# A change to a kernel

A Trainium2 kernel in raw Bass. Each change is traced through the code before it is run; then its result is given, and at the end why.

## The inputs

From the reference program:

~~~python
D_MODEL = 1024
BATCH = 1
SEQ = 256
DEPTH = 2
HEAD_DIM = 64
ROPE_DIM = HEAD_DIM // 4
ROPE_THETA = 500000.0
NORM_EPS = 1e-6
NEG_INF = -1e30
FORCE_SCORE = 1e6
NSA_HEADS = 8
NSA_KV_GROUPS = 2
NSA_HPG = NSA_HEADS // NSA_KV_GROUPS
CMP_LEN = 32
CMP_STRIDE = 16
SLC_BLOCK = 64
SLC_TOPK = 16
WINDOW = 512
FOX_HEADS = 8
Q_BLOCK = 128
SLC_SUB = 32
NSA_Q = NSA_HEADS * HEAD_DIM
NSA_KV = NSA_KV_GROUPS * HEAD_DIM
NSA_GATES = 3 * NSA_HEADS
FOX_W = FOX_HEADS * HEAD_DIM
A_SPLITS = (NSA_Q, NSA_KV, NSA_KV, NSA_KV, NSA_KV, NSA_KV, NSA_KV, NSA_GATES, FOX_W, FOX_W, FOX_W, FOX_HEADS)
IN_A_WIDTH = sum(A_SPLITS)
MIX_A_WIDTH = NSA_Q + FOX_W
GLA_HEADS = 4
GLA_DK = D_MODEL // 2
GLA_DV = D_MODEL
GLA_DK_HEAD = GLA_DK // GLA_HEADS
GLA_DV_HEAD = GLA_DV // GLA_HEADS
GLA_RANK = 16
GLA_TAU = 16.0
GLA_CHUNK = 64
C_SPLITS = (GLA_DK, GLA_DK, GLA_DV, GLA_DV, GLA_RANK)
IN_C_WIDTH = sum(C_SPLITS)
D_FF = ((8 * D_MODEL // 3 + 127) // 128) * 128
N_EXPERTS = 8
TOP_K = 2
~~~

The reference program's inputs, by name, type and shape:

~~~text
x: float32 [1, 256, 1024]
a_norm: float32 [1, 1024]
a_w_in: float32 [1, 1024, 2848]
a_q_norm: float32 [1, 64]
a_k_norm: float32 [1, 64]
a_pe_k: float32 [1, 32, 64]
a_pe_v: float32 [1, 32, 64]
a_cmp_k_w1: float32 [1, 2048, 64]
a_cmp_k_w2: float32 [1, 64, 64]
a_cmp_v_w1: float32 [1, 2048, 64]
a_cmp_v_w2: float32 [1, 64, 64]
a_gate_bias: float32 [1, 24]
a_fox_q_norm: float32 [1, 64]
a_fox_k_norm: float32 [1, 64]
a_fox_f_bias: float32 [1, 8]
a_w_out: float32 [1, 1024, 1024]
f_norm: float32 [1, 1024]
f_w_gate: float32 [1, 1024, 2816]
f_w_up: float32 [1, 1024, 2816]
f_w_down: float32 [1, 2816, 1024]
c_norm: float32 [1, 1024]
c_w_in: float32 [1, 1024, 3088]
c_w_a2: float32 [1, 16, 512]
c_b_a: float32 [1, 512]
c_o_norm: float32 [1, 256]
c_w_out: float32 [1, 1024, 1024]
m_norm: float32 [1, 1024]
m_router: float32 [1, 1024, 8]
m_w_gate: float32 [1, 8, 1024, 2816]
m_w_up: float32 [1, 8, 1024, 2816]
m_w_down: float32 [1, 8, 2816, 1024]
~~~

## The kernel

This version passes the check below. Parts that the changes do not touch are left out, as marked.

~~~python
from contextlib import ExitStack
import concourse.bass as bass
import numpy as np
from concourse import mybir
F32 = mybir.dt.float32
F32R = mybir.dt.float32r
BF16 = mybir.dt.bfloat16
I32 = mybir.dt.int32
U32 = mybir.dt.uint32
ALU = mybir.AluOpType
ACT = mybir.ActivationFunctionType
AX = mybir.AxisListType
P = 128
SEQ, DM = 256, 1024
NT = SEQ // P
NK = DM // P
HD = 64
# ... lines 18 to 25 left out
BLK = 512
# ... lines 27 to 29 left out
NE = 8
CAP = 128
TURN, GATHER = 4, 6
# ... lines 33 to 35 left out
GH = 4
# ... lines 37 to 45 left out
U_MOE = U_C_OUT + 2 * NK // UB
EXP_UNITS = NCH * CHUNK_UNITS
# ... lines 48 to 52 left out
C_ID, C_TRI, C_ONES, C_IOTA, C_LEV = 0, 128, 256, 384, 512
# ... lines 54 to 64 left out
R_NORM = 290
# ... lines 66 to 69 left out
R_END = R_PE + 2 * 16
# ... lines 71 to 115 left out
def trunk(nc, x_d, w_d, const_d, mask_d, small_d, comp_d, wa2_d, row_d, out_d):
    ctx = ExitStack()
    with ctx:
        def sb(name, shape, dt=F32):
            return ctx.enter_context(nc.sbuf_tensor(name, shape, dt))
# ... lines 121 to 126 left out
        hn = sb("hn", [P, NT, DM])
        hT_hi = sb("hT_hi", [P, NK, SEQ], F32R)
        hT_lo = sb("hT_lo", [P, NK, SEQ], F32R)
# ... lines 130 to 133 left out
        sml = sb("sml", [P, R_END])
        wa2 = sb("wa2", [32, 512])
        ss = sb("ss", [P, NT])
        rstd = sb("rstd", [P, NT])
        mhalf = sb("mhalf", [P, 32])
        esc = sb("esc", [P, 2, 512])
# ... lines 140 to 158 left out
        ident = cst[:, C_ID:C_ID + P]
        tri = cst[:, C_TRI:C_TRI + P]
        ones = cst[:, C_ONES:C_ONES + P]
        iota = cst[:, C_IOTA:C_IOTA + P]
        mident = msk[:, 1024:1024 + P]
        bank = [ctx.enter_context(nc.psum_tensor(f"bank{i}", [P, 512], F32)) for i in range(8)]
# ... lines 165 to 167 left out
        proj = [proj4[:, i, :, :] for i in (5, 0, 2, 3, 4, 1)]
# ... lines 169 to 230 left out
        arena_ctx.close()
        sg = sb("sg", [P, 2, CH])
# ... lines 233 to 252 stand in the diff
            assert tab_at[0] + n <= 600
            tab_at[0] += n
# ... lines 255 to 263 left out
        picked = cf(16).rearrange("p (t n) -> p t n", t=2)
        cur = cf(4).rearrange("p (w t) -> p w t", w=2)
        over = cf(2 * NE).rearrange("p (w n) -> p w n", w=2)
# ... lines 267 to 273 left out
        slot_token = cf(NE).bitcast(I32)
        token_id = cst[:, C_TOK:C_TOK + NT].bitcast(I32)
# ... lines 276 to 288 stand in the diff
        def turned_before(g):
            return sum(NT * NK if j in GAINED else NT * 2 for j in range(g))
        def gain_col(g, k):
            return R_ON + k % 2 if g == 4 else R_NORM + NK * GAINED[g] + k
        def turned_at(g, t, k):
            return turned_before(g) + (t * NK + k + 1 if g in GAINED else t * 2 + k // 4 + 1)
# ... lines 295 to 321 left out
        def _(sp):
# ... lines 323 to 328 left out
            sp.dma_start(sml[:, :], small_d[:, :]).then_inc(S["gain_in"], 16)
# ... lines 330 to 355 left out
            sp.wait_ge(S["route"], 1)
# ... lines 357 to 371 left out
        def _(pool):
            chain = [0]
            def link(ins):
                chain[0] += 1
                ins.then_inc(S["pool_chain"], 1)
                pool.wait_ge(S["pool_chain"], chain[0])
# ... lines 378 to 382 left out
            def norm(n):
                pool.wait_ge(S["ss"], NT * (n + 1))
                inv_root(rstd[:], ss[:], DM, NT, "rstd")
# ... lines 386 to 392 left out
            norm(1)
            norm(2)
# ... lines 395 to 403 stand in the diff
            nc.gpsimd.dma_start(table_d.rearrange("(p n) o -> p (n o)", p=P), tab_zero).then_inc(S["tables_zero"], 16)
            nc.gpsimd.dma_start(sums_d[Y_NONE:Y_NONE + 1, :], zero_row).then_inc(S["tables_zero"], 16)
# ... lines 406 to 410 left out
                                                 bass.IndirectOffsetOnAxis(table_at[:, 2 * w + t:2 * w + t + 1], 0),
                                                 token_id[:, t:t + 1], None).then_inc(S["table_out"], 16)
# ... lines 413 to 421 stand in the diff
                pool.wait_ge(S["xg_psum"], 2 * (n - 1))
                nc.gpsimd.indirect_dma_start(hn[:, n % 2, :], None, tokens_d[:, :],
# ... lines 424 to 434 left out
            for i in range(4):
                nc.gpsimd.indirect_dma_start(picks[:, i, :], None, sums_d[:, :],
# ... lines 437 to 439 left out
        def _(pe):
            mm = nc.tensor.matmul
# ... lines 442 to 456 left out
            def keep_busy(n, b):
                for _ in range(n):
                    mm(bank[b][:, :], mident, msk[:, 0:512], start=True, stop=True)
# ... lines 460 to 500 left out
            def in_group(cg):
                if cg >= 2:
                    pe.wait_ge(S["proj"], 2 * (cg - 1))
# ... lines 504 to 511 left out
            pe.wait_ge(S["proj"], 2)
            for v in range(2):
# ... lines 514 to 517 left out
                last.then_inc(S["kc_psum"], 1)
# ... lines 519 to 521 left out
            pe.wait_ge(S["blk"], 4)
# ... lines 523 to 787 left out
            pe.wait_ge(S["zb"], GH)
# ... lines 789 to 803 left out
            by_tile(U_C_IN, 5, (2, 3), None, (1, 4),
                    lambda: transposes(gm, 4, 0, lambda half: pe.wait_ge(S["mixed"], 2 * (half + 1))))
            by_tile(U_C_OUT, 0, C_OUT_BANKS[0], 4, (0, 4),
                    lambda: transposes(gm, 4, 1, lambda half: pe.wait_ge(S["mixed"], GH + 2 * (half + 1))))
# ... lines 808 to 810 left out
            keep_busy(3, 5)
            small_products(5, sw_router, bank[4][0:16, 0:SEQ]).then_inc(S["logitsT_psum"], 1)
            keep_busy(3, 5)
            pe.wait_ge(S["logitsT"], 1)
            for t in range(NT):
                last = mm(bank[4][:, SEQ + t * 8:SEQ + t * 8 + 8], hact[0:16, 0, t * P:(t + 1) * P],
                          cst[0:16, C_FOLD:C_FOLD + NE], start=True, stop=True)
            last.then_inc(S["logits"], 1)
            keep_busy(12, 5)
# ... lines 820 to 846 stand in the diff
                    if i < 2:
                        pe.wait_ge(S["ysb"], kth * 2 + half + 1)
                    mm(bank[DRAIN_BANKS[i]][:, :], combT[:, t, :], y_hi[:, half * BLK:(half + 1) * BLK],
                       start=True, stop=False)
                    mm(bank[DRAIN_BANKS[i]][:, :], combT[:, t, :], y_lo[:, half * BLK:(half + 1) * BLK],
                       start=False, stop=True).then_inc(S["scat"], 1)
            def expert(e, base, par, fresh=False, drain=False, second=False):
# ... lines 854 to 857 left out
                def m_gate_up(c, half):
                    w = split_unit(pos_g(c, half, fresh))
                    tokens = slice(par * P, (par + 1) * P)
                    for k in range(4 * half, 4 * half + 4):
                        last = mm3(bank[(par + c) % 2][:, :], hT_hi[:, k, tokens], hT_lo[:, k, tokens], *w(k % 4),
                                   k == 0, k == NK - 1)
                    last.then_inc(S["units_used"], 1)
                def m_hidden_T(c):
                    pe.wait_ge(S["m_hact"], e * NCH + (c + 1))
                    if c or not fresh:
                        pe.wait_ge(S["m_h2T"], e * NCH + c)
                    for j in range(2):
                        last = nc.tensor.transpose(bank[2][:, j * P:(j + 1) * P],
                                                   hact[:, (par + c) % 2, j * P:(j + 1) * P], ident)
                    last.then_inc(S["m_h2T_psum"], 1)
                def m_down(c):
                    w = split_unit(pos_d(c, drain))
                    pe.wait_ge(S["m_h2T"], e * NCH + (c + 1))
# ... lines 876 to 878 left out
                    for j in range(2):
                        for half in range(2):
                            last = mm3(bank[4 + half][:, :], h2_hi[:, (par + c) % 2, j * P:(j + 1) * P],
                                       h2_lo[:, (par + c) % 2, j * P:(j + 1) * P], *w(2 * j + half),
# ... lines 883 to 906 stand in the diff
                        half = c - GATHER - 1
                        pe.wait_ge(S[("rows_even", "rows_odd")[(e + 1) % 2]], 16 * ((e + 2) // 2))
                        turn_rows(half, (e + 1) % 2, (3, 7)[half])
                    if c >= 2 or not fresh:
                        m_down(c - 2)
                if drain:
                    m_hidden_T(NCH - 1)
                    m_down(NCH - 2)
                    m_down(NCH - 1)
# ... lines 916 to 926 stand in the diff
            with pe.Fori(NE, NE + OVER_ROUNDS) as e:
                with pe.If(n_over > e - NE):
                    expert(e, U_END, 0, fresh=True, drain=True, second=True)
        @block.scalar
        def _(act):
            A = nc.scalar.activation
            def norm(n, t):
# ... lines 934 to 939 left out
                A(hn[:, t, :], x[:, t, :], ACT.Square, accum_out=ss[:, t:t + 1]).then_inc(S["ss"], 1)
            def split(u):
# ... lines 942 to 944 left out
                nc.scalar.copy(whi[:, u % SPLIT, :, :], raw[:, u % RAW, :, :]).then_inc(S["w_hi"], 1)
            def turned(g, t):
                cols = slice(t * P, (t + 1) * P)
                for half in range(2):
                    src = bank[TURN_BANKS[g][t][half]]
                    act.wait_ge(S["hT_psum"], 4 * g + 2 * t + half + 1)
                    if g not in GAINED:
                        nc.scalar.copy(hT_hi[:, half * 4:half * 4 + 4, cols],
                                       src[:, :].rearrange("p (k n) -> p k n", k=4)).then_inc(S["hT_hi"], 1)
                        continue
                    for j in range(4):
                        k = half * 4 + j
                        gc = gain_col(g, k)
                        A(hT_hi[:, k, cols], src[:, j * P:(j + 1) * P], ACT.Copy, scale=sml[:, gc:gc + 1])\
                          .then_inc(S["hT_hi"], 1)
# ... lines 960 to 968 left out
            for parts, src in small_weights:
                nc.scalar.copy(parts[:, :, 0, :], src).then_inc(S["sw_hi"], 1)
            act.wait_ge(S["rstd"], 1)
            for cg in range(A_IN_CG):
# ... lines 973 to 975 left out
                for t in range(NT):
                    A(proj[cg][:, t, 0:w], bank[4 + 2 * (cg % 2) + t][:, 0:w], ACT.Copy, scale=rstd[:, t:t + 1])\
                      .then_inc(S["proj"], 1)
                if cg < A_IN_CG - 1:
                    split(2 * cg + 5)
                if cg == 2:
                    act.wait_ge(S["hid_in"], 1)
                    A(gel[0:HD, 1, 0:60], gel[0:HD, 2, 0:60], ACT.Tanh, scale=0.7978845608028654).then_inc(S["tanh"], 1)
                    act.wait_ge(S["gate_z"], 1)
                    A(gat, gat, ACT.Exp, scale=-1.0).then_inc(S["gate_e"], 1)
                    act.wait_ge(S["fox_z"], 1)
                    A(fz[:, 2, :], fz[:, 1, :], ACT.Exp, scale=-1.0).then_inc(S["act_chain"], 1)
                    act.wait_ge(S["act_chain"], 1)
                    A(fz[:, 3, :], fz[:, 2, :], ACT.Ln, bias=1.0).then_inc(S["fox_l"], 1)
# ... lines 990 to 995 left out
            A(sc, sc, ACT.Exp, scale=HD ** -0.5).then_inc(S["cmp_e"], 1)
# ... lines 997 to 1002 left out
            for u in range(AU):
# ... lines 1004 to 1008 left out
                for j in range(n):
                    last = A(pbuf[:, u % 2, j * kw:(j + 1) * kw], bank[SCORE_BANKS[u % 3]][:, j * kw:(j + 1) * kw], ACT.Exp,
                             scale=HD ** -0.5, bias=negm[:, seq_of(u), h0 + j:h0 + j + 1],
# ... lines 1012 to 1023 left out
            act.wait_ge(S["rstd"], 2)
            n_steps = len(steps)
            for i, (c, t) in enumerate(steps):
# ... lines 1027 to 1032 left out
                A(sg[:, i % 2, :], bank[i % 2][:, 0:CH], ACT.Silu, scale=rstd[:, t:t + 1]).then_inc(S["silu"], 1)
                if t and c < NCH - 1:
                    split(freed + 3)
                if i >= 1:
                    act.wait_ge(S["h2T_psum"], i)
                    nc.scalar.copy(h2_hi[:, (i - 1) % 2, :], bank[2][:, 0:CH]).then_inc(S["h2_hi"], 1)
# ... lines 1039 to 1042 left out
            nc.scalar.copy(h2_hi[:, (n_steps - 1) % 2, :], bank[2][:, 0:CH]).then_inc(S["h2_hi"], 1)
# ... lines 1044 to 1050 left out
            nc.scalar.copy(roots, bank[7][:, 0:SEQ]).then_inc(S["roots"], 1)
            split(U_C_IN + 3)
            act.wait_ge(S["z"], 1)
            for h in range(GH):
                A(gz.rearrange("p (t h n) -> p t h n", t=NT, h=GH)[:, :, h, :],
                  bank[4 + h // 2][:, h % 2 * SEQ:(h % 2 + 1) * SEQ].rearrange("p (t n) -> p t n", t=NT),
                  ACT.Identity, bias=sml[:, R_BA + h:R_BA + h + 1]).then_inc(S["zb"], 1)
            act.wait_ge(S["zb"], GH)
            A(ge, gz, ACT.Abs).then_inc(S["absz"], 1)
            act.wait_ge(S["absz"], 1)
            A(ge, ge, ACT.Exp, scale=-1.0).then_inc(S["act_chain"], 1)
            act.wait_ge(S["act_chain"], 2)
            A(ge, ge, ACT.Ln, bias=1.0).then_inc(S["soft"], 1)
            split(U_C_IN + 4)
            act.wait_ge(S["logd"], 1)
            A(ga, gz, ACT.Exp, scale=1.0 / 16.0).then_inc(S["decay"], 1)
            split(U_C_IN + 5)
            split(U_C_IN + 6)
            def vr(cg, only=None):
                half = cg % 2
                for t in range(NT) if only is None else (only,):
# ... lines 1072 to 1077 left out
                    A(dst, b[:, :], ACT.Copy if cg < 4 else ACT.Silu, scale=rstd[:, t:t + 1]).then_inc(S["gla_vr"], 1)
            def level_copy(l):
# ... lines 1080 to 1085 left out
                nc.scalar.copy(block_of(level_k(l), l - 1, 1), block_of(level_k(l - 1), l - 1, 1))                  .then_inc(S["lev_copy"], 1)
            def far_copy():
# ... lines 1088 to 1091 left out
                nc.scalar.copy(block_of(kfar, NLEV - 1, 1), block_of(level_k(NLEV - 1)[:, 0:512], NLEV - 1, 1))                  .then_inc(S["lev_copy"], 1)
# ... lines 1093 to 1117 left out
            nc.scalar.copy(far, bank[LEVEL_BANKS[NLEV]][:, :]).then_inc(S["far_sb"], 1)
# ... lines 1119 to 1128 left out
            split(U_MOE)
            turned(5, 0)
            norm(3, 0)
# ... lines 1132 to 1154 stand in the diff
                act.wait_ge(S["units_used"], U_MOE + (e + 1) * EXP_UNITS)
                if e:
                    act.wait_ge(S["y_stored"], 16 * e)
                for half in range(2):
                    nc.scalar.copy(ybuf[:, half * BLK:(half + 1) * BLK], bank[4 + half][:, :]).then_inc(S["y_out"], 1)
            def final_sums(e, used):
                act.wait_ge(S["units_used"], used)
                for half in range(2):
                    A(y_hi[:, half * BLK:(half + 1) * BLK], bank[4 + half][:, :], ACT.Copy, scale=gslot[:, 0:1])\
                      .then_inc(S["y_hi"], 1)
            def expert(e, base, par, loads, fresh=False, drain=False, second=False):
                def split_unit(pos):
# ... lines 1167 to 1171 left out
                                e * EXP_UNITS + (U_MOE + (max(pos - SPLIT + 1, 0) if second else pos - SPLIT + 1)))
                    nc.scalar.copy(whi[:, u % SPLIT, :, :], raw[:, u % RAW, :, :]).then_inc(S["w_hi"], 1)
                def hidden_turned(c):
# ... lines 1175 to 1183 stand in the diff
                    if c == 2 and not fresh:
                        store_sums(e - 1)
                    split_unit(pos_g(c, 0, fresh) + SPLIT)
                    act.wait_ge(S["units_used"], e * EXP_UNITS + (U_MOE + pos_g(c, 1, fresh) + 1))
                    A(sg[:, (par + c) % 2, :], bank[(par + c) % 2][:, 0:CH], ACT.Silu).then_inc(S["m_silu"], 1)
# ... lines 1189 to 1191 left out
                    if drain and c == TURN:
                        act.wait_ge(S["combT_psum"], e - NE + 2)
                        nc.scalar.copy(gslot[:, :], bank[6][:, 2 * P:2 * P + 1])
# ... lines 1195 to 1209 stand in the diff
            act.wait_ge(S["route"], 1)
            n_over = act.value_load(ovi[0:1, 0:1], min_val=0, max_val=OVER_ROUNDS)
            with act.Fori(NE, NE + OVER_ROUNDS) as e:
# ... lines 1213 to 1215 left out
        def _(dve):
            V = nc.vector
            chain = [0]
            def link(ins):
                chain[0] += 1
                ins.then_inc(S["dve_chain"], 1)
                dve.wait_ge(S["dve_chain"], chain[0])
            def bc(ap, axis, n):
                a = ap.unsqueeze(axis)
                shape = list(a.shape)
                shape[axis] = n
                return a.to_broadcast(shape)
            def split(u):
                dve.wait_ge(S["w_hi"], u + 1)
                V.tensor_tensor(wlo[:, u % SPLIT, :, :], raw[:, u % RAW, :, :], whi[:, u % SPLIT, :, :].bitcast(F32),
                                ALU.subtract).then_inc(S["w_lo"], 1)
            def turned(g, t):
                cols = slice(t * P, (t + 1) * P)
                for half in range(2):
                    src = bank[TURN_BANKS[g][t][half]]
                    if g not in GAINED:
                        at = (slice(None), slice(half * 4, half * 4 + 4), cols)
                        dve.wait_ge(S["hT_hi"], turned_at(g, t, half * 4))
                        V.tensor_tensor(hT_lo[at], src[:, :].rearrange("p (k n) -> p k n", k=4),
                                        hT_hi[at].bitcast(F32), ALU.subtract).then_inc(S["hT"], 1)
                        continue
                    dve.wait_ge(S["hT_hi"], turned_at(g, t, half * 4 + 3))
                    for j in range(4):
                        k = half * 4 + j
                        gc = gain_col(g, k)
# ... lines 1246 to 1288 left out
            for v in range(2):
                dve.wait_ge(S["kc_psum"], v + 1)
                src = bank[v][0:HD, :].rearrange("p (g n) -> p g n", g=NG)
                V.tensor_copy(kc2[0:HD, v, :, :], src).then_inc(S["kc"], 1)
                V.tensor_copy(kc2[HD:P, v, :, 0:SEQ - 1], src[:, :, 1:SEQ]).then_inc(S["kc"], 1)
            dve.wait_ge(S["kc"], 4)
            for v in range(2):
                for g in range(NG):
# ... lines 1297 to 1299 left out
                    V.tensor_tensor(blkT[:, v, 8:16, g, :], first[:, :, 1:NCMP + 1], bc(pe_[:, 8:16], 2, NCMP),
                                    ALU.add).then_inc(S["blk"], 1)
# ... lines 1302 to 1309 left out
            dve.wait_ge(S["proj"], 4)
            V.tensor_tensor(gat.rearrange("p (t n) -> p t n", t=NT), proj[1][:, :, 256:280],
                            bc(sml[:, R_GB:R_GB + 24], 1, NT), ALU.add).then_inc(S["gate_z"], 1)
# ... lines 1313 to 1324 left out
            V.tensor_tensor(uu, uu, xh, ALU.mult).then_inc(S["hid_in"], 1)
# ... lines 1326 to 1332 left out
            V.tensor_tensor(gel[0:HD, 3, 0:60], gel[0:HD, 1, 0:60], xh, ALU.mult).then_inc(S["gelu"], 1)
# ... lines 1334 to 1501 left out
            dve.wait_ge(S["zb"], GH)
            V.scalar_tensor_tensor(gz, gz, 0.0, ge, ALU.min, ALU.subtract).then_inc(S["logd"], 1)
# ... lines 1504 to 1506 left out
            def level_up(l):
# ... lines 1508 to 1516 left out
                if l == NLEV:
# ... lines 1518 to 1521 left out
                    V.tensor_tensor(block_of(kfar, l - 1, 0), block_of(level_k(l - 1)[:, 0:512], l - 1, 0),
                                    last[:, 0:GH, 1:2].to_broadcast([P, GH, 64]), ALU.mult).then_inc(S["lev"], 1)
# ... lines 1524 to 1531 left out
                V.tensor_tensor(total(l), pairs[:, :, 0], pairs[:, :, 1], ALU.mult).then_inc(S["dve_chain"], 1)
                chain[0] += 1
            def take_same():
                for t in range(NT):
                    dve.wait_ge(S["lev_psum"], t + 1)
                    V.tensor_tensor(att[:, t, :].rearrange("p (h n) -> p h n", h=GH),
                                    bank[4 + t][:, :].rearrange("p (h n) -> p h n", h=GH), bc(ident, 1, GH), ALU.mult)                     .then_inc(S["lev_taken"], 1)
            def take(l):
# ... lines 1540 to 1548 left out
                V.copy_predicated(dst, bc(mask, 1, NT * GH), src).then_inc(S["lev_taken"], 1)
            def mixed(t, heads_):
                dve.wait_ge(S["gla_rstd"], t + 1)
                for h in heads_:
# ... lines 1553 to 1555 left out
                    V.scalar_tensor_tensor(gm[:, t, h * 256:(h + 1) * 256], b[:, i % 2 * 256:(i % 2 + 1) * 256],
                                           ors[:, i:i + 1], gr[:, t, h * 256:(h + 1) * 256], ALU.mult, ALU.mult)                     .then_inc(S["mixed"], 1)
# ... lines 1558 to 1580 left out
            mixed(0, (0, 1))
            mixed(0, (2, 3))
            turned(4, 0)
            mixed(1, (0, 1))
            split(U_C_IN + 13)
            mixed(1, (2, 3))
# ... lines 1587 to 1592 left out
            residual(U_C_OUT, 1, 0, C_OUT_BANKS, 6)
            turned(5, 0)
            residual(U_C_OUT, 1, 1, C_OUT_BANKS, 6)
# ... lines 1596 to 1608 stand in the diff
                                     ALU.mult))
            for t in range(NT):
                link(V.max(mx[:, t, :], lg[:, t, :]))
                link(V.max_index(mxi[:, t, :], mx[:, t, :], lg[:, t, :]))
            link(V.tensor_copy(idf, mxi[:, :, :]))
            V.tensor_tensor(ee, mx[:, :, 1], mx[:, :, 0], ALU.subtract).then_inc(S["gap"], 1)
# ... lines 1615 to 1618 left out
            V.tensor_tensor(picked, oh[:, 0, :, :], oh[:, 1, :, :], ALU.add).then_inc(S["picked"], 1)
            def gates():
                dve.wait_ge(S["gap_exp"], 1)
                link(V.tensor_scalar(w12[:, :, 0], ee, 1.0, None, ALU.add))
                link(V.reciprocal(w12[:, :, 0], w12[:, :, 0]))
                link(V.tensor_tensor(w12[:, :, 1], w12[:, :, 0], ee, ALU.mult))
                link(V.memset(gate[:, :, :], 0.0))
                for t in range(NT):
# ... lines 1627 to 1640 stand in the diff
                link(V.tensor_tensor(osel, osel, bc(over[:, 0, :], 1, R), ALU.mult))
                for col in (slot, gate):
                    link(V.tensor_tensor(ovt, bc(col[:, :, 0:NE], 2, R), bc(osel, 1, NT), ALU.mult))
                    link(V.tensor_reduce(col[:, :, NE:NE + R], ovt, AX.X, ALU.add))
                link(V.tensor_scalar(slot[:, :, NE:NE + R], slot[:, :, NE:NE + R], -float(CAP), None, ALU.add))
                link(V.tensor_tensor(osel, osel, bc(iota[:, 0:NE], 1, R), ALU.mult))
                link(V.tensor_reduce(ovf[:, 1:1 + R], osel, AX.X, ALU.add))
                V.tensor_copy(ovi[:, :], ovf[0:1, :]).then_inc(S["route"], 1)
            def prepare(col, k, before_gates=None):
                V.tensor_copy(cur[:, 0, :].unsqueeze(2), slot[:, :, bass.ds(col, 1)]).then_inc(S["cur"], 1)
                dve.wait_ge(S["cur"], k * 2 + 1)
                V.tensor_scalar(disp[:, 0, :], iota, cur[:, 0, 0:1], None, ALU.is_equal)
                V.tensor_scalar(disp[:, 1, :], iota, cur[:, 0, 1:2], None, ALU.is_equal).then_inc(S["disp"], 1)
                if before_gates is not None:
                    before_gates()
                V.tensor_copy(cur[:, 1, :].unsqueeze(2), gate[:, :, bass.ds(col, 1)]).then_inc(S["cur"], 1)
            def positions():
# ... lines 1658 to 1660 left out
                link(V.tensor_tensor(spot, oh, bc(own, 1, 2), ALU.mult))
                link(V.tensor_reduce(four(rank_of), spot, AX.X, ALU.add))
                link(V.tensor_tensor(spot, oh, bc(bc(iota[:, 0:NE], 1, NT), 1, 2), ALU.mult))
                link(V.tensor_reduce(four(which), spot, AX.X, ALU.add))
                link(V.scalar_tensor_tensor(pos, rank_of, float(NE), which, ALU.mult, ALU.add))
                link(V.tensor_scalar(fits, rank_of, float(CAP), None, ALU.is_lt))
                dump = cst[:, C_DUMP:C_DUMP + 4]
                link(V.tensor_tensor(aim, pos, dump, ALU.subtract))
                link(V.tensor_tensor(aim, aim, fits, ALU.mult))
                V.tensor_tensor(table_at, aim, dump, ALU.add).then_inc(S["table_at"], 1)
                link(V.scalar_tensor_tensor(kept, which, float(NE - 1), fits, ALU.is_lt, ALU.mult))
                link(V.tensor_tensor(pos, pos, rank_of, ALU.subtract))
# ... lines 1673 to 1701 stand in the diff
            def sums_lower(kth):
                for half in range(2):
                    dve.wait_ge(S["y_hi"], kth * 2 + half + 1)
                    ys = slice(half * BLK, (half + 1) * BLK)
                    V.scalar_tensor_tensor(y_lo[:, ys], bank[4 + half][:, :], gslot[:, 0:1], y_hi[:, ys].bitcast(F32),
                                           ALU.mult, ALU.subtract).then_inc(S["ysb"], 1)
            def scattered(kth):
                for i in range(4):
                    t, half = i // 2, i % 2
                    dve.wait_ge(S["scat"], kth * 4 + i + 1)
                    xs = x[:, t, half * BLK:(half + 1) * BLK]
                    V.tensor_tensor(xs, xs, bank[DRAIN_BANKS[i]][:, :], ALU.add).then_inc(S["x_ready"], 1)
            def expert(e, base, par, fresh=False, drain=False, second=False):
                def split_unit(pos):
# ... lines 1716 to 1719 left out
                    V.tensor_tensor(wlo[:, u % SPLIT, :, :], raw[:, u % RAW, :, :],
                                    whi[:, u % SPLIT, :, :].bitcast(F32), ALU.subtract).then_inc(S["w_lo"], 1)
                def hidden_lower(c):
                    dve.wait_ge(S["m_h2_hi"], e * NCH + (c + 1))
                    V.tensor_tensor(h2_lo[:, (par + c) % 2, :], bank[2][:, 0:CH],
                                    h2_hi[:, (par + c) % 2, :].bitcast(F32), ALU.subtract).then_inc(S["m_h2T"], 1)
# ... lines 1726 to 1733 stand in the diff
                    split_unit(pos_g(c, 0, fresh) + SPLIT)
                    dve.wait_ge(S["m_silu"], e * NCH + (c + 1))
                    V.tensor_tensor(hact[:, (par + c) % 2, :], sg[:, (par + c) % 2, :],
                                    bank[(par + c) % 2][:, CH:2 * CH], ALU.mult).then_inc(S["m_hact"], 1)
                    split_unit(pos_g(c, 1, fresh) + SPLIT)
                    if c or not fresh:
                        hidden_lower(c - 1)
# ... lines 1741 to 1755 stand in the diff
                    hidden_lower(NCH - 1)
# ... lines 1757 to 1767 stand in the diff
            dve.wait_ge(S["route"], 1)
            n_over = dve.value_load(ovi[0:1, 0:1], min_val=0, max_val=OVER_ROUNDS)
# ... lines 1770 to 1772 left out
def pack_blocks(w):
    rows, cols = w.shape
    n = -(-cols // BLK)
    out = np.zeros((n, rows // P, P, BLK), np.float32)
    for c in range(n):
        part = w[:, c * BLK:(c + 1) * BLK]
        out[c, :, :, :part.shape[1]] = part.reshape(rows // P, P, -1)
    return out.reshape(-1, P, BLK)
# ... lines 1781 to 1791 left out
def layout(inp):
# ... lines 1793 to 1795 left out
    qa, kc, vc, ksl, vsl, kwn, vwn, ga, qb, kb, vb, fb = np.split(w, cut, axis=1)
# ... lines 1797 to 1807 left out
    for e in range(NE):
        blocks = pack_ffn(a(inp["m_w_gate"])[0, e], a(inp["m_w_up"])[0, e], a(inp["m_w_down"])[0, e])
        units = blocks.reshape(NCH, CHUNK_UNITS, UB, P, BLK).transpose(0, 1, 3, 2, 4).reshape(NCH, CHUNK_UNITS, P, -1)
        at = U_MOE + e * EXP_UNITS
# ... lines 1812 to 1814 left out
    for at, name in ((R_QN, "a_q_norm"), (R_KN, "a_k_norm"), (R_FQ, "a_fox_q_norm"), (R_FK, "a_fox_k_norm"),
                     (R_GB, "a_gate_bias"), (R_FB, "a_fox_f_bias")):
# ... lines 1817 to 1830 left out
    return {"x": a(inp["x"])[0], "weights": stream, "constants": constants(), "masks": masks(), "small": small,
            "compress": comp, "w_a2": np.tile(a(inp["c_w_a2"])[0], (2, 1)),
            "norm_row": np.tile(a(inp["m_norm"])[0], (P, 1))}
# ... lines 1834 to 1854 left out
~~~

## The check

Each version is built for the chip and then run in the instruction-level simulator with its race detector on. The run must end, and the outputs must be finite and agree with the reference within bounds. A version can fail by a data race, a semaphore race, a deadlock, NaN or inf, wrong values, a read of memory that it has not written, or a refusal by the build. The simulator fills memory that was never written with NaN and refuses most reads of bytes that still belong to an earlier tile.

## Change 1, to the kernel above

~~~diff
--- before.py
+++ after.py
@@ -233,20 +233,19 @@
         hact = sb("hact", [P, 2, CH])
         h2_hi = sb("h2_hi", [P, 2, CH], F32R)
         h2_lo = sb("h2_lo", [P, 2, CH], F32R)
-        hn_hi = sb("hn_hi", [P, NT, DM], F32R)
-        hn_lo = sb("hn_lo", [P, NT, DM], F32R)
+        picks = sb("picks", [P, 4, DM])
+        hng = sb("hng", [P, NT, DM])
         y_hi = sb("y_hi", [P, DM], F32R)
         y_lo = sb("y_lo", [P, DM], F32R)
-        disp = sb("disp", [P, NT, P], F32R)
+        disp = sb("disp", [P, NT, P])
         combT = sb("combT", [P, NT, P], F32R)
         gslot = sb("gslot", [P, 1])
         ybuf = sb("ybuf", [P, DM])
-        picks = sb("picks", [P, 4, DM])
         mtab = sb("mtab", [P, 600])
         tokens_d = nc.dram_tensor("tokens", (SEQ, DM), F32, kind="Internal").ap()
         sums_d = nc.dram_tensor("sums", (Y_NONE + 1, DM), F32, kind="Internal").ap()
         table_d = nc.dram_tensor("table", (TABLE, 1), I32, kind="Internal").ap()
-        hng, norm_row, zero_row = picks[:, 0:NT, :], picks[:, 3, :], picks[0:1, 2, :]
+        norm_row, zero_row = picks[:, 3, :], picks[0:1, 2, :]
         tab_at = [0]
         def cf(n):
             a_ = mtab[:, tab_at[0]:tab_at[0] + n]
@@ -276,13 +275,13 @@
         NAMES = """x_in x_in1 ident_in gain_in const_in tile0 late_in w_hi w_lo units_used x_ready ss rstd root_diag roots_psum roots
             hT_psum hT_hi hT sw_hi sw_lo
             dve_chain act_chain pool_chain
-            hn_lo hn_hi y_hi xg_tmp xg_hi h2_hi m_h2_hi proj kc_psum kc blk hid hid_in tanh gelu cmp2
+            y_hi xg_hi h2_hi m_h2_hi proj kc_psum kc blk hid hid_in tanh gelu cmp2
             cmp2_sb kcmp_ss kcmp_rstd kcmp kcmpT_psum kcmpT vrep vbd head_ss head_rstd head_done gate_z
             gate_e fox_z fox_l fox_lf cum aug headT_psum headT foxT_psum foxT cmp_s cmp_d cmp_e cmp_p
             cmp_pT_psum cmp_pT cmp_o scores rowmax probs probsT_psum probsT pv o_done gu silu hact h2T_psum
             h2T a1 a1_sb z zb absz soft logd decay gla_qk gla_vr lev lev_copy lev_psum lev_taken far_sb gla_o gla_ss
-            gla_rstd mixed first_rows logitsT_psum logitsT logits gap gap_exp picked rank route disp
-            combT_psum combT rows_psum rows xg_psum xg cur m_silu m_hact m_h2T_psum m_h2T ysb scat out
+            gla_rstd mixed first_rows logitsT_psum logitsT logits gap gap_exp picked rank count route disp
+            combT_psum combT xg_psum xg cur m_silu m_hact m_h2T_psum m_h2T ysb scat out
             norm_row zeroed tables_zero hng tokens_out table_at table_out slot_token rows_even rows_odd y_out y_stored sums_at picks_in""".split()
         S = {n: sem(n) for n in NAMES}
         s_loaded = [sem(f"loaded{i}") for i in range(RAW)]
@@ -395,9 +394,12 @@
             for t in range(NT):
                 pool.wait_ge(S["gla_ss"], GH * (t + 1))
                 inv_root(ors[:, t * GH:(t + 1) * GH], oss[:, t * GH:(t + 1) * GH], 256, GH, "gla_rstd")
+            pool.wait_ge(S["mixed"], NT * GH)
+            nc.gpsimd.dma_start(norm_row, row_d[:, :]).then_inc(S["norm_row"], 16)
             norm(3)
-            pool.wait_ge(S["hn_hi"], NT)
-            nc.gpsimd.dma_start(norm_row, row_d[:, :]).then_inc(S["norm_row"], 16)
+            pool.wait_ge(S["hng"], NT)
+            for t in range(NT):
+                nc.gpsimd.dma_start(tokens_d[t * P:(t + 1) * P, :], hng[:, t, :]).then_inc(S["tokens_out"], 16)
             nc.gpsimd.memset(tab_zero, 0).then_inc(S["zeroed"], 1)
             nc.gpsimd.memset(zero_row, 0.0).then_inc(S["zeroed"], 1)
             pool.wait_ge(S["zeroed"], 2)
@@ -413,9 +415,6 @@
             pool.wait_ge(S["table_out"], 64)
             nc.gpsimd.dma_start(slot_token, table_d[0:NE * CAP, :].rearrange("(p e) o -> p (e o)", e=NE))\
               .then_inc(S["slot_token"], 16)
-            pool.wait_ge(S["hng"], NT)
-            for t in range(NT):
-                nc.gpsimd.dma_start(tokens_d[t * P:(t + 1) * P, :], hng[:, t, :]).then_inc(S["tokens_out"], 16)
             pool.wait_ge(S["tokens_out"], 16 * NT)
             pool.wait_ge(S["slot_token"], 16)
             def fetch_rows(n):
@@ -820,27 +819,24 @@
             pe.wait_ge(S["picked"], 1)
             mm(bank[1][:, 0:8], tri, picked[:, 0, :], start=True, stop=True)
             mm(bank[1][:, 8:16], ones, picked[:, 0, :], start=True, stop=False)
-            mm(bank[1][:, 8:16], tri, picked[:, 1, :], start=False, stop=True)
-            mm(bank[1][:, 16:24], ones, picked[:, 0, :], start=True, stop=False)
-            mm(bank[1][:, 16:24], ones, picked[:, 1, :], start=False, stop=True).then_inc(S["rank"], 1)
-            def gather_rows(j, k):
+            mm(bank[1][:, 8:16], tri, picked[:, 1, :], start=False, stop=True).then_inc(S["rank"], 1)
+            mm(bank[2][:, 0:8], ones, picked[:, 0, :], start=True, stop=False)
+            mm(bank[2][:, 0:8], ones, picked[:, 1, :], start=False, stop=True).then_inc(S["count"], 1)
+            def dispatch(k):
+                pe.wait_ge(S["hng"], NT)
                 pe.wait_ge(S["disp"], k + 1)
                 for half in range(2):
-                    c = slice(half * BLK, (half + 1) * BLK)
-                    for t in range(NT):
-                        mm(bank[6 + half][:, :], disp[:, t, :], hn_hi[:, t, c], start=(t == 0), stop=False)
-                        last = mm(bank[6 + half][:, :], disp[:, t, :], hn_lo[:, t, c], start=False, stop=(t == NT - 1))
-                    last.then_inc(S["rows_psum"], 1)
+                    for j in range(4):
+                        c = slice((half * 4 + j) * P, (half * 4 + j + 1) * P)
+                        for t in range(NT):
+                            last = mm(bank[(3, 7)[half]][:, j * P:(j + 1) * P], hng[:, t, c], disp[:, t, :],
+                                      start=(t == 0), stop=(t == NT - 1))
+                    last.then_inc(S["xg_psum"], 1)
             def turn_rows(half, rows, b):
                 for j in range(4):
                     c = slice((half * 4 + j) * P, (half * 4 + j + 1) * P)
                     last = nc.tensor.transpose(bank[b][:, j * P:(j + 1) * P], hn[:, rows, c], ident)
                 last.then_inc(S["xg_psum"], 1)
-            def gather(j, half):
-                pe.wait_ge(S["rows"], j * 2 + half + 1)
-                if half:
-                    pe.wait_ge(S["xg_tmp"], j * 2 + 1)
-                turn_rows(half, 0, 3)
             def scatter(kth):
                 for i in range(4):
                     t, half = i // 2, i % 2
@@ -883,24 +879,23 @@
                                        first and j == 0, final and j == 1)
                     last.then_inc(S["units_used"], 1)
                 if second:
-                    gather_rows(e - NE + 1, e - NE + 2)
-                    gather(e - NE + 1, 0)
-                    gather(e - NE + 1, 1)
-                pe.wait_ge(S["xg"], (e + 1) * 2)
+                    dispatch(e - NE + 2)
                 for c in range(NCH):
                     if c >= 2 or not fresh:
                         pe.wait_ge(S["m_hact"], e * NCH + (c - 1))
-                    m_gate_up(c, 0)
-                    m_gate_up(c, 1)
+                    for half in range(2):
+                        if c == 0:
+                            pe.wait_ge(S["xg"], e * 2 + half + 1)
+                        m_gate_up(c, half)
                     if c or not fresh:
                         m_hidden_T(c - 1)
                     if drain and c == TURN:
                         pe.wait_ge(S["disp"], e - NE + 3)
                         pe.wait_ge(S["cur"], (e - NE + 2) * 2 + 2)
                         for t in range(NT):
-                            nc.tensor.transpose(bank[6][:, t * P:(t + 1) * P], disp[:, t, :].bitcast(F32), ident)
+                            nc.tensor.transpose(bank[6][:, t * P:(t + 1) * P], disp[:, t, :], ident)
                         for t in range(NT):
-                            last = mm(bank[6][:, 2 * P:2 * P + 1], disp[:, t, :].bitcast(F32), cur[:, 1, t:t + 1],
+                            last = mm(bank[6][:, 2 * P:2 * P + 1], disp[:, t, :], cur[:, 1, t:t + 1],
                                       start=(t == 0), stop=(t == NT - 1))
                         last.then_inc(S["combT_psum"], 1)
                     if not drain and c in (GATHER + 1, GATHER + 2):
@@ -916,11 +911,7 @@
                     pe.wait_ge(S["combT"], e - NE + 2)
                     scatter(e - NE + 1)
             keep_busy(4, 5)
-            pe.wait_ge(S["hn_lo"], 2)
-            gather_rows(0, 0)
-            gather(0, 0)
-            gather(0, 1)
-            keep_busy(7, 5)
+            dispatch(0)
             for e in range(NE):
                 expert(e, U_MOE + e * EXP_UNITS, e % 2, fresh=(e == 0), drain=(e == NE - 1))
             n_over = pe.value_load(ovi[0:1, 0:1], min_val=0, max_val=OVER_ROUNDS)
@@ -1132,23 +1123,13 @@
             split(U_MOE + 1)
             turned(5, 1)
             norm(3, 1)
-            act.wait_ge(S["rstd"], 4)
-            for t in range(NT):
-                A(hn_hi[:, t, :], x[:, t, :], ACT.Copy, scale=rstd[:, t:t + 1]).then_inc(S["hn_hi"], 1)
+            act.wait_ge(S["logitsT_psum"], 1)
+            nc.scalar.copy(hact[0:16, 0, :], bank[4][0:16, 0:SEQ]).then_inc(S["logitsT"], 1)
             split(U_MOE + 2)
             act.wait_ge(S["gap"], 1)
             A(ee, ee, ACT.Exp).then_inc(S["gap_exp"], 1)
-            def gathered_rows(j):
-                for half in range(2):
-                    act.wait_ge(S["rows_psum"], j * 2 + half + 1)
-                    nc.scalar.copy(hn[:, 0, half * BLK:(half + 1) * BLK], bank[6 + half][:, :]).then_inc(S["rows"], 1)
-            def gathered(j, par, half):
-                act.wait_ge(S["xg_tmp"], j * 2 + half + 1)
-                nc.scalar.copy(hT_hi[:, half * 4:half * 4 + 4, par * P:(par + 1) * P],
-                               esc[:, half, :].rearrange("p (k n) -> p k n", k=4)).then_inc(S["xg_hi"], 1)
-            def fetched(n, half):
+            def fetched(n, par, half):
                 act.wait_ge(S["xg_psum"], n * 2 + half + 1)
-                par = n % 2
                 nc.scalar.copy(hT_hi[:, half * 4:half * 4 + 4, par * P:(par + 1) * P],
                                bank[(3, 7)[half]][:, :].rearrange("p (k n) -> p k n", k=4)).then_inc(S["xg_hi"], 1)
             def store_sums(e):
@@ -1175,9 +1156,8 @@
                     act.wait_ge(S["m_h2T_psum"], e * NCH + (c + 1))
                     nc.scalar.copy(h2_hi[:, (par + c) % 2, :], bank[2][:, 0:CH]).then_inc(S["m_h2_hi"], 1)
                 if second:
-                    gathered_rows(e - NE + 1)
-                    gathered(e - NE + 1, par, 0)
-                    gathered(e - NE + 1, par, 1)
+                    for half in range(2):
+                        fetched(e, par, half)
                     for pos in range(SPLIT):
                         split_unit(pos)
                 for c in range(NCH):
@@ -1195,15 +1175,14 @@
                         nc.scalar.copy(combT[:, :, :], bank[6][:, 0:2 * P].rearrange("p (t n) -> p t n", t=NT))\
                           .then_inc(S["combT"], 1)
                     if not drain and c in (GATHER + 2, GATHER + 3):
-                        fetched(e + 1, c - GATHER - 2)
+                        fetched(e + 1, 1 - par, c - GATHER - 2)
                     if c >= 2 or not fresh:
                         split_unit(pos_d(c - 2, drain) + SPLIT)
                 if drain:
                     hidden_turned(NCH - 1)
                     final_sums(e, (e + 1) * EXP_UNITS + U_MOE)
-            gathered_rows(0)
-            gathered(0, 0, 0)
-            gathered(0, 0, 1)
+            for half in range(2):
+                fetched(0, 0, half)
             for e in range(NE):
                 first = U_MOE + e * EXP_UNITS
                 expert(e, first, e % 2, lambda pos: 16 * ((first + pos) // RAW + 1), fresh=(e == 0), drain=(e == NE - 1))
@@ -1596,13 +1575,11 @@
             split(U_MOE + 1)
             turned(5, 1)
             dve.wait_ge(S["rstd"], 4)
-            def tokens_lower(t):
-                dve.wait_ge(S["hn_hi"], t + 1)
-                V.scalar_tensor_tensor(hn_lo[:, t, :], x[:, t, :], rstd[:, t:t + 1], hn_hi[:, t, :].bitcast(F32),
-                                       ALU.mult, ALU.subtract).then_inc(S["hn_lo"], 1)
-            dve.wait_ge(S["logitsT_psum"], 1)
-            V.tensor_copy(hact[0:16, 0, :], bank[4][0:16, 0:SEQ]).then_inc(S["logitsT"], 1)
-            tokens_lower(0)
+            def normed(t):
+                V.scalar_tensor_tensor(hng[:, t, :], x[:, t, :], rstd[:, t:t + 1], norm_row, ALU.mult, ALU.mult)\
+                 .then_inc(S["hng"], 1)
+            dve.wait_ge(S["norm_row"], 16)
+            normed(0)
             dve.wait_ge(S["logits"], 1)
             for t in range(NT):
                 link(V.tensor_scalar(lg[:, t, :], bank[4][:, SEQ + 8 * t:SEQ + 8 * t + 8], rstd[:, t:t + 1], None,
@@ -1627,14 +1604,15 @@
                     link(V.tensor_scalar(gate[:, t, 0:8], oh[:, 0, t, :], w12[:, t, 0:1], None, ALU.mult))
                     link(V.scalar_tensor_tensor(gate[:, t, 0:8], oh[:, 1, t, :], w12[:, t, 1:2], gate[:, t, 0:8],
                                                 ALU.mult, ALU.add))
-            tokens_lower(1)
+            normed(1)
             dve.wait_ge(S["rank"], 1)
             dve.wait_ge(S["picked"], 1)
             link(V.tensor_tensor(slot[:, :, 0:8], bank[1][:, 0:16].rearrange("p (t n) -> p t n", t=NT), picked, ALU.mult))
-            V.tensor_scalar(over[:, 0, :], bank[1][:, 16:24], float(CAP), None, ALU.is_gt)
             link(V.tensor_scalar(slot[:, :, 0:8], slot[:, :, 0:8], -1.0, None, ALU.add))
             def overflow():
                 R = OVER_ROUNDS
+                dve.wait_ge(S["count"], 1)
+                link(V.tensor_scalar(over[:, 0, :], bank[2][:, 0:8], float(CAP), None, ALU.is_gt))
                 link(V.tensor_tensor_scan(over[:, 1, :], ones[:, 0:8], over[:, 0, :], 0.0, ALU.mult, ALU.add))
                 V.tensor_copy(ovf[:, 0:1], over[:, 1, 7:8])
                 link(V.tensor_tensor(osel, bc(over[:, 1, :], 1, R), bc(iota[:, 1:R + 1], 2, NE), ALU.is_equal))
@@ -1673,29 +1651,14 @@
                 link(V.scalar_tensor_tensor(pos, pos, float(-Y_NONE), kept, ALU.add, ALU.mult))
                 V.tensor_scalar(sums_at, pos, float(Y_NONE), None, ALU.add).then_inc(S["sums_at"], 1)
                 link(V.tensor_tensor(four(w_kept), four(kept), w12.rearrange("p t w -> p w t"), ALU.mult))
-            def normed(t):
-                dve.wait_ge(S["norm_row"], 16)
-                V.scalar_tensor_tensor(hng[:, t, :], x[:, t, :], rstd[:, t:t + 1], norm_row, ALU.mult, ALU.mult)\
-                 .then_inc(S["hng"], 1)
             def combine(w, t):
                 i = 2 * w + t
                 dve.wait_ge(S["picks_in"], 64)
                 dve.wait_ge(S["x_ready"], X_MOE + i)
                 V.scalar_tensor_tensor(x[:, t, :], picks[:, i, :], w_kept[:, i:i + 1], x[:, t, :], ALU.mult, ALU.add)\
                  .then_inc(S["x_ready"], 1)
-            def gathered(j, half):
-                dve.wait_ge(S["xg_psum"], half + 1 if j is None else (j + NE - 1) * 2 + half + 1)
-                gc = R_NORM + NK * 3 + 4 * half
-                V.tensor_tensor(esc[:, half, :].rearrange("p (k n) -> p k n", k=4),
-                                bank[3][:, :].rearrange("p (k n) -> p k n", k=4),
-                                bc(sml[:, gc:gc + 4], 2, P), ALU.mult).then_inc(S["xg_tmp"], 1)
-            def gathered_lower(n, par, half):
+            def fetched_lower(n, par, half):
                 at = (slice(None), slice(half * 4, half * 4 + 4), slice(par * P, (par + 1) * P))
-                dve.wait_ge(S["xg_hi"], n * 2 + half + 1)
-                V.tensor_tensor(hT_lo[at], esc[:, half, :].rearrange("p (k n) -> p k n", k=4),
-                                hT_hi[at].bitcast(F32), ALU.subtract).then_inc(S["xg"], 1)
-            def fetched_lower(n, half):
-                at = (slice(None), slice(half * 4, half * 4 + 4), slice(n % 2 * P, (n % 2 + 1) * P))
                 dve.wait_ge(S["xg_hi"], n * 2 + half + 1)
                 V.tensor_tensor(hT_lo[at], bank[(3, 7)[half]][:, :].rearrange("p (k n) -> p k n", k=4),
                                 hT_hi[at].bitcast(F32), ALU.subtract).then_inc(S["xg"], 1)
@@ -1726,8 +1689,7 @@
                 if second:
                     prepare(e, e - NE + 2)
                     for half in range(2):
-                        gathered(e - NE + 1, half)
-                        gathered_lower(e, par, half)
+                        fetched_lower(e, par, half)
                     for pos in range(SPLIT):
                         split_unit(pos)
                 for c in range(NCH):
@@ -1741,15 +1703,13 @@
                     if fresh and not drain:
                         if c == 0:
                             positions()
-                        if c in (1, 2):
-                            normed(c - 1)
                         if c == TURN + 1:
-                            dve.wait_ge(S["rows_psum"], 2)
+                            dve.wait_ge(S["xg_psum"], 2)
                             prepare(NE - 1, 1)
                     if drain and not fresh and c in (6, 7, 8, 9):
                         combine((c - 6) // 2, c % 2)
                     if not drain and c in (GATHER + 2, GATHER + 3):
-                        fetched_lower(e + 1, c - GATHER - 2)
+                        fetched_lower(e + 1, 1 - par, c - GATHER - 2)
                     if c >= 2 or not fresh:
                         split_unit(pos_d(c - 2, drain) + SPLIT)
                 if drain:
@@ -1757,11 +1717,9 @@
                     sums_lower(e - NE + 1)
                     scattered(e - NE + 1)
             prepare(0, 0, gates)
+            for half in range(2):
+                fetched_lower(0, 0, half)
             split(U_MOE + 2)
-            gathered(None, 0)
-            gathered_lower(0, 0, 0)
-            gathered(None, 1)
-            gathered_lower(0, 0, 1)
             overflow()
             for e in range(NE):
                 expert(e, U_MOE + e * EXP_UNITS, e % 2, fresh=(e == 0), drain=(e == NE - 1))
~~~

### Trace

1. Hunks in order.
   - Allocation: `hn_hi` and `hn_lo` go, `picks` moves up, `hng` becomes its own F32 tensor, `disp` becomes F32.
   - Names: `hn_lo hn_hi xg_tmp rows_psum rows` go, `count` comes.
   - Pool: a `mixed` wait and the `norm_row` DMA now precede `norm(3)`. The token stores precede the memsets.
   - PE: counts move to bank 2. `dispatch` replaces `gather_rows` and `gather`, with banks 3 and 7. The `xg` wait is split by half.
   - ACT: the `logitsT` copy arrives, and `fetched(n, par, half)` replaces `gathered*`.
   - DVE: `normed` moves early, the `over` comparison moves into `overflow`, and `fetched_lower` takes `par`.

2. Space. The old pair was 8192+8192 bytes per partition. `picks` is 4·1024·4 = 16384 bytes and fits exactly there if allocation runs in order. `hng` adds 8192 and the old `picks` place loses 16384, so the total falls by 8192.

3. Is every `hng` byte written before use? `normed(0)` and `normed(1)` write both rows with all 1024 columns. `dispatch` has `pe.wait_ge(S["hng"], NT)`, and Pool waits for the same 2 before its DMAs. `norm_row` is loaded with increment 16, and DVE has `dve.wait_ge(S["norm_row"], 16)` before `normed(0)`. `rstd` is guarded by `dve.wait_ge(S["rstd"], 4)`. Nothing later writes `hng`, so overflow rounds still find it.

4. `norm_row` is `picks[:, 3, :]`. Could the picks gather or the zero memset overwrite it while DVE reads? Pool waits `hng` 2 before both, and those increments fire when the two readers complete. `zero_row` is `picks[0:1, 2, :]`, a different row.

5. The early DMA into `norm_row` lands while C_OUT work is still ahead, and memory after `arena_ctx.close()` may be shared with earlier tensors. The added `pool.wait_ge(S["mixed"], NT * GH)` is 8. The four `mixed` calls give 2 each, so 8 is reached only after the last. It covers DVE reads of `gr` and everything upstream of them. `gm` is still read by PE transposes after that. Whether `gm` shares bytes with row 3 is decided in lines 169 to 230, left out. Nothing printed shows an overlap. No cycle exists: `mixed` needs `gla_rstd`, which Pool issues before this wait.

6. Other shifted tensors (`hng`, `mtab`, `y_hi`) are first written after `rstd` 4 or later. `norm(3)` waits `ss` 8, which depends on the finished residuals, so GLA readers are behind. That closes the shift for these.

7. Router path. PE increments `logitsT_psum`. ACT then copies `bank[4][0:16, 0:SEQ]` to `hact[0:16, 0, :]` (256 wide) and increments `logitsT`. PE waits for that before the fold matmuls write bank 4 again, so ACT and PE do not meet in the bank. DVE reads bank 4 after `logits`. ACT's earlier work, `turned(5,1)` and `norm(3,1)`, needs no logits. DVE's next `hact` write comes after `logits`, hence after PE's read.

8. Counts. Bank 1 columns 0:8, then 8:16, are closed groups issued in order. The second `first_mm` clears only bits, and data stays. `rank` fires on the last of them. PE then writes bank 2 while DVE reads bank 1: different banks. `overflow` waits `count` 1 and reads `bank[2][:, 0:8]`, and the new `link` orders `over[:, 0, :]` before the scan. The next PE write to bank 2 is `m_hidden_T(0)`, which waits `m_hact` 1. DVE issues that product after `overflow`, whose linked waits prove the read complete.

9. Earlier users of bank 2: PE waits `picked`, which follows `logits`, which follows `turned(5, 1)` on DVE and ACT. The residual readers feed x and `ss` before that as well.

10. `dispatch` arithmetic. The stationary operand `hng[:, t, c]` is 128 tokens × 128 features and the moving one `disp[:, t, :]` is 128 tokens × 128 slots, both F32 in SBUF. The output is features × slots, the layout `turn_rows` produces. For each j the group is t=0 start, t=1 stop, finished before j+1. So a bit clear in the same bank harms no open group. `mm` is already used with F32 operands (`tri`, `picked`). Gain is inside `hng`, so dropping `esc` and `R_NORM` scaling applies it once. The `.bitcast(F32)` removals match the new `disp` type.

11. Semaphore values.
   - `dispatch(0)` gives `xg_psum` 1 and 2. Turns in experts 0 to 6 give two each, reaching 16. Round e=8 gives 17, 18; `fetched(8, 0, half)` waits 8·2+half+1 = 17, 18.
   - `xg_hi` and `xg` follow the same sequence. Expert 0 waits `xg` 1 then 2, expert 3 waits 7 then 8, expert 8 waits 17 then 18.
   - Half 0 reads k=0..3 and half 1 reads k=4..7, matching each half's writes.
   - `disp`: k=0 waits 1. `prepare(NE-1, 1)` gives 2 and `prepare(8, 2)` gives 3, and `dispatch(2)` waits 3.

12. Is `disp` overwritten while read? `prepare(NE - 1, 1)` now waits `xg_psum` 2, which the last matmul of `dispatch(0)` raises. MATMULs complete in program order, so all reads are done. In a round, DVE reaches the next `prepare` only after `scattered`, which waits `scat`, later than both the dispatch and the transposes.

13. Banks 3 and 7. After half 0, ACT reads bank 3 while PE writes 7. DVE reads bank 3 only after `xg_hi`, which ACT's copy raises. `turn_rows` at c=7,8 comes after PE waited `xg` for the previous readers. If `DRAIN_BANKS` contains 3 or 7, a round's dispatch still waits `disp`, raised by DVE after `scattered` read them and after the `cur` wait.

14. `fetched(e + 1, 1 - par, ...)`: par is e%2, so 1-par is (e+1)%2 for e=0..6. The round uses par 0. The old par-0 rows were last read by expert 6, or by the previous round, whose `final_sums` waits `units_used`.

15. `hn`: row 0 is no longer used by `gathered_rows` and `gather`. `turn_rows` for expert 1 reads row 1 and raises 3, 4; a fetch of n=3 into row 1 waits 2·(3-1)=4. Row 1's ACT scratch write is covered by Pool's `ss` 8. The waits for n=1 are partly left out, but that `ss` wait is printed and earlier.

16. Deadlock from Pool's earlier `hng` wait? `normed(1)` precedes `rank`, `gates` and `positions` on DVE and needs only `norm_row`, `rstd` and earlier router steps. `table_at` comes later, and Pool asks for it later. The token stores still precede `pool.wait_ge(S["tokens_out"], 16 * NT)` = 32. PE's dispatch needs `disp`, which is raised before `gates` runs. ACT raises `gap_exp` before `fetched(0,...)`. No cycle forms.

17. Weighing: counts, banks and types close. The riskiest new access is the early `norm_row` DMA, guarded by `pool.wait_ge(S["mixed"], NT * GH)`, with its aliasing against `gm` undecided in unseen lines. No printed line yields a fault, so the forecast is a pass, with a data race as the remaining danger.

Verdict before the run: it passes the check (chance of passing: 77 in 100).

### Result

The version passed the check. It also gave the right result on a Trainium2 chip.

## Why change 1 passed

A near version failed with a data race:

~~~text
PsumBankConflict: PSUM bank conflict (core 0): DVE READ(bank0) and the earlier PE WRITE(bank0) both use PSUM bank 0, partitions 0-31, and nothing orders them: the earlier instruction is PE instruction #2310 and engine DVE is only synchronized with PE instructions through #2298.
Prior Instruction I-3431 :  PE Matmult out=[dt.float32@bank0_set:[[512, 128], [1, 512]]] in=[dt.float32r@whi_set+5632:[[6144, 128], [1, 512]], dt.float32r@hT_lo_set+768:[[2048, 128], [1, 128]]] start_tensor_calc=False stop_tensor_calc=False tile_size=(128, 128) tile_position=(0, 0)  update:S[units_used]++1
[cut]
~~~

From that version to this one:

~~~diff
--- before.py
+++ after.py
@@ -821,6 +821,6 @@
             mm(bank[1][:, 8:16], ones, picked[:, 0, :], start=True, stop=False)
             mm(bank[1][:, 8:16], tri, picked[:, 1, :], start=False, stop=True).then_inc(S["rank"], 1)
-            mm(bank[0][:, 0:8], ones, picked[:, 0, :], start=True, stop=False)
-            mm(bank[0][:, 0:8], ones, picked[:, 1, :], start=False, stop=True).then_inc(S["count"], 1)
+            mm(bank[2][:, 0:8], ones, picked[:, 0, :], start=True, stop=False)
+            mm(bank[2][:, 0:8], ones, picked[:, 1, :], start=False, stop=True).then_inc(S["count"], 1)
             def dispatch(k):
                 pe.wait_ge(S["hng"], NT)
@@ -1613,5 +1613,5 @@
                 R = OVER_ROUNDS
                 dve.wait_ge(S["count"], 1)
-                link(V.tensor_scalar(over[:, 0, :], bank[0][:, 0:8], float(CAP), None, ALU.is_gt))
+                link(V.tensor_scalar(over[:, 0, :], bank[2][:, 0:8], float(CAP), None, ALU.is_gt))
                 link(V.tensor_tensor_scan(over[:, 1, :], ones[:, 0:8], over[:, 0, :], 0.0, ALU.mult, ALU.add))
                 V.tensor_copy(ovf[:, 0:1], over[:, 1, 7:8])
~~~

The easiest place to break is the PSUM bank for the overflow count. `fetched_lower(0, 0, half)` raises `xg` before DVE runs `overflow()`. The printed PE waits at c=0 are only `xg` 1 and 2 (any weight waits of `split_unit` are in left-out lines), so `m_gate_up(0, half)` can write `bank[(par + c) % 2]`, bank 0, while `overflow()` is still pending.

The near version kept the count in `bank[0][:, 0:8]`. Its message names a `units_used` matmul into bank 0 with `hT_lo_set+768`, which is k=3 at 256 per k, the end of half 0. #2310 less #2298 is 12, four k of likely three products each. The DVE read is the `over[:, 0, :]` comparison: it is the only DVE instruction that the repair changes, and the repair removes the race. `count` orders that read after the count matmuls, but nothing orders it against the later gate/up writes.

In bank 2 the next PE write is `m_hidden_T(0)`, behind `pe.wait_ge(S["m_hact"], e * NCH + (c + 1))`, value 1. DVE raises that after `overflow()`, whose comparison is closed by `link`. The deciding rule is in the Trainium skill's PSUM page: two engines on one bank and quadrant must be ordered, whatever the columns. The message applies it. Bank 0 on a chip: not run.

The trace in hindsight. The forecast was right. Step 8 decided it: it found bank 2's next writer and the `m_hact` 1 wait behind `overflow()`. Recounted: `xg_psum` is 2 after `dispatch(0)`, 16 after experts 0 to 6, then 17 and 18; `mixed` reaches 8; space falls by 8192 bytes per partition. Steps 5, 9, 13 and 15 rested partly on left-out lines: the placement of `gm`, the residual banks, `DRAIN_BANKS` and the waits for n=1. The passing run leaves no race from the early `norm_row` DMA in the simulator, and the chip result was right. Step 17 ranked that DMA as riskiest; the near version failed instead at the bank choice that step 8 closed. The trace named no second fault.

To carry over. When a small PSUM result moves to another bank and its read is postponed, find the next PE writer of the new bank and check that its wait is raised only after that read completes. A semaphore from the producing matmul does not hold back later writers.
